# Two decoder layers with windowed attention, causal convolution, feed-forward and gated embedding

A Trainium2 kernel in Tile, and a series of changes to it. Each change is traced through the code, then its result is given.

The kernel first records every operation of two layers in a `Program`; `op` derives dependencies from overlapping boxes of the values that it reads and writes. `schedule` then simulates the five engines, picks ready operations by rank in `ORDER`, and gives each value that is not `fixed` a numbered slot of its kind (23 `hf`, 21 `pair`, eight PSUM banks and so on). `emit` issues the operations in the resulting `order`; each SBUF slot is a tag with one buffer, so a tile waits until the previous tile of its tag is released. Products with the weights split both operands into a rounded part and a remainder and accumulate three products per 128-row block in PSUM. Scalar, Vector and GpSimd do the softmax, normalisation, convolution and splitting, and DMA issued from `sync` moves weights, state and results.

## The inputs

The reference program's inputs, by name, type and shape:

~~~text
x_prompt: float32 [1, 512, 1024]
x_sample: float32 [8, 4, 1024]
p_prompt: float32 [2, 1, 512, 256]
p_sample: float32 [2, 8, 4, 256]
cache_k: float32 [2, 8, 128, 2, 64]
cache_v: float32 [2, 8, 128, 2, 64]
state_conv: float32 [2, 8, 30, 512]
g_mix: float32 [2, 1024]
w_in: float32 [2, 1024, 1792]
sinks: float32 [2, 8]
w_dw: float32 [2, 31, 512]
b_dw: float32 [2, 512]
ln_g: float32 [2, 512]
ln_b: float32 [2, 512]
w_pw2: float32 [2, 512, 512]
g_attn_out: float32 [2, 512]
g_conv_out: float32 [2, 512]
w_o: float32 [2, 1024, 1024]
g_ffn: float32 [2, 1024]
w_up: float32 [2, 1024, 4096]
w_down: float32 [2, 4096, 1024]
g_ple: float32 [2, 1024]
w_ple_gate: float32 [2, 1024, 1024]
w_ple: float32 [2, 256, 1024]
g_final: float32 [1024]
~~~

## The kernel

This version passes the check below.

~~~python
import heapq
from contextlib import ExitStack
import numpy as np
import concourse.bass as bass
import concourse.tile as tile
from concourse import mybir
F32 = mybir.dt.float32
F32R = mybir.dt.float32r
AF = mybir.ActivationFunctionType
ALU = mybir.AluOpType
AX = mybir.AxisListType
D = 1024
KD = D // 128
SEQ = 512
NB, NJ = 8, 4
NS = NB * NJ
T = SEQ + NS
HT = T // 2
L = 2
HD = 64
NH = 8
WIN = 128
CK = 31
HIST = CK - 1
DC = 512
EPS = 1e-6
NPAR = 168
US = HIST + SEQ
UW = US + NB * (HIST + NJ)
LD_IN, LD_PLE, LD_OA, LD_PW, LD_OC, LD_FFN, LD_GATE = 0, 14, 16, 20, 22, 26, 90
ORDER = ("st h u0 k v u1 q0 att0 q1 att1 u2 q2 att2 u3 q3 att3 satt ple an "
         "conv0 conv1 conv2 conv3 ln pw cn oc oa ffn gate").split()
SLOTS = {"pair": 21, "hf": 23, "raw": 3, "wh": 3, "wl": 3, "sm": 24, "bank": 8}
COLS = {"pair": 1088, "hf": T, "raw": 1024, "wh": 1024, "wl": 1024, "sm": 8}
RESERVE = {"pair": 3, "hf": 4, "sm": 6, "bank": 2}
KINDS = set(SLOTS) | {"bank2"}
class Val:
    def __init__(self, kind, shape, dt, name):
        self.kind, self.shape, self.dt, self.name = kind, tuple(shape), dt, name
        self.real = None
        self.slot = None
        self.acc = []
        self.users = 0
class Ap:
    def __init__(self, val, chain, p, idx):
        self.val, self.chain, self.p, self.idx = val, chain, p, idx
    def _new(self, step, p=None, idx=None):
        return Ap(self.val, self.chain + (step,), self.p if p is None else p, self.idx if idx is None else idx)
    def __getitem__(self, key):
        if not isinstance(key, tuple):
            key = (key,)
        k0 = key[0]
        p = range(self.p.start, self.p.stop)[k0]
        return self._new(("get", key), p, self.idx[key[1:]])
    def view(self, *dims):
        return self._new(("view", dims), None, self.idx.reshape(dims))
    def perm(self, *order):
        return self._new(("perm", order), None, self.idx.transpose(order))
    def f32(self):
        return self._new(("f32",))
    def unsq(self, axis):
        return self._new(("unsq", axis), None, np.expand_dims(self.idx, axis - 1))
    def bc(self, *shape):
        return self._new(("bc", shape))
    def win(self, n, w):
        return self._new(("win", n, w))
    def box(self):
        ext = max([s[1] + s[2] - 2 for s in self.chain if s[0] == "win"], default=0)
        return self.p.start, self.p.stop, int(self.idx.min()), int(self.idx.max()) + 1 + ext
    def real(self):
        r = self.val.real
        for s in self.chain:
            if s[0] == "get":
                r = r[s[1]]
            elif s[0] == "view":
                n = len(s[1])
                names = "abcdef"[:n]
                r = r.rearrange("p (" + " ".join(names) + ") -> p " + " ".join(names), **dict(zip(names, s[1])))
            elif s[0] == "perm":
                names = "abcdef"[:len(s[1])]
                r = r.rearrange("p " + " ".join(names) + " -> p " + " ".join(names[k] for k in s[1]))
            elif s[0] == "f32":
                r = r.bitcast(F32)
            elif s[0] == "unsq":
                r = r.unsqueeze(s[1])
            elif s[0] == "bc":
                r = r.to_broadcast(list(s[1]))
            elif s[0] == "win":
                d = list(r.ap)
                r = bass.AP(r.tensor, r.offset, d[:-1] + [[1, s[1]], [1, s[2]]])
        return r
def over(a, b):
    return a[0] < b[1] and b[0] < a[1] and a[2] < b[3] and b[2] < a[3]
class Op:
    __slots__ = ("eng", "calls", "dur", "prio", "deps", "outs", "vals", "allocs", "n", "succ", "ready", "end",
                 "start", "func", "lat", "bytes")
class Program:
    def __init__(self):
        self.ops = []
        self.base = 0
        self.seq = 0
        self.n = 0
    def sec(self, name, l=0):
        self.base = (l * len(ORDER) + ORDER.index(name)) * 100000
    def val(self, kind, shape, dt=F32, name="t"):
        self.n += 1
        v = Val(kind, shape, dt, f"{name}{self.n}")
        free = int(np.prod(shape[1:]))
        return Ap(v, (), range(0, shape[0]), np.arange(free).reshape(shape[1:]))
    def op(self, eng, calls, dur, func=None, nbytes=0):
        o = Op()
        o.eng, o.calls, o.dur, o.func, o.bytes = eng, calls, dur, func, nbytes
        o.prio = (self.base, self.seq)
        self.seq += 1
        deps = {}
        vals = {}
        for outs, ins in ((c[2], c[3]) for c in calls):
            for k, a in list(ins.items()) + list(outs.items()):
                if not isinstance(a, Ap):
                    continue
                v = a.val
                vals[id(v)] = v
                w = k in outs
                b = a.box()
                keep = []
                for (bb, ww, oo) in v.acc:
                    if oo is not o and (w or ww) and over(b, bb):
                        deps[id(oo)] = oo
                        if w and b[0] <= bb[0] and b[1] >= bb[1] and b[2] <= bb[2] and b[3] >= bb[3]:
                            continue
                    keep.append((bb, ww, oo))
                v.acc = keep
                if not (keep and keep[-1] == (b, w, o)):
                    v.acc.append((b, w, o))
        o.deps = list(deps.values())
        o.vals = list(vals.values())
        for v in o.vals:
            v.users += 1
        o.allocs = [v for v in o.vals if v.users == 1 and v.kind in KINDS]
        self.ops.append(o)
        return o
    def schedule(self):
        for o in self.ops:
            o.n = len(o.deps)
            o.succ = []
            o.ready = 0.0
        for o in self.ops:
            for d in o.deps:
                d.succ.append(o)
        free = {k: list(range(n)) for k, n in SLOTS.items()}
        left = {id(v): v.users for o in self.ops for v in o.vals}
        want = {k: [] for k in SLOTS}
        for o in self.ops:
            for v in o.allocs:
                heapq.heappush(want["bank" if v.kind == "bank2" else v.kind], (o.prio, id(v), v))
        engs = sorted({o.eng for o in self.ops})
        wait = {e: [] for e in engs}
        heap = {e: [] for e in engs}
        now = {e: 0.0 for e in engs}
        dma = 0.0
        table = None
        events = []
        order = []
        for o in self.ops:
            if o.n == 0:
                heapq.heappush(wait[o.eng], (0.0, o.prio, id(o), o))
        def can(o):
            need = {}
            new = [v for v in o.vals if v.slot is None and v.kind in KINDS]
            for v in new:
                k = "bank" if v.kind == "bank2" else v.kind
                need[k] = need.get(k, 0) + (2 if v.kind == "bank2" else 1)
            for k, n in need.items():
                fr = free[k]
                if len(fr) < n:
                    return False
                w = want[k]
                while w and w[0][2].slot is not None:
                    heapq.heappop(w)
                if w and w[0][0] < o.prio and len(fr) - n < RESERVE.get(k, 0):
                    return False
                if k == "bank" and any(v.kind == "bank2" for v in new):
                    if not any(b % 2 == 0 and b + 1 in fr for b in fr):
                        return False
            return True
        t = 0.0
        left_ops = len(self.ops)
        while left_ops:
            while events and events[0][0] <= t:
                _, _, o = heapq.heappop(events)
                for v in o.vals:
                    left[id(v)] -= 1
                    if left[id(v)] == 0 and v.slot is not None:
                        if v.kind == "bank2":
                            free["bank"] += [v.slot, v.slot + 1]
                        else:
                            free[v.kind].append(v.slot)
            progress = False
            for e in engs:
                w, h = wait[e], heap[e]
                while w and w[0][0] <= t:
                    _, p, i, o = heapq.heappop(w)
                    heapq.heappush(h, (p, i, o))
                if now[e] > t or not h:
                    continue
                skipped = []
                pick = None
                while h and len(skipped) < 40:
                    item = heapq.heappop(h)
                    if can(item[2]):
                        pick = item[2]
                        break
                    skipped.append(item)
                for s in skipped:
                    heapq.heappush(h, s)
                if pick is None:
                    continue
                o = pick
                for v in o.vals:
                    if v.slot is not None or v.kind not in KINDS:
                        continue
                    if v.kind == "bank2":
                        fr = free["bank"]
                        b = min(b for b in fr if b % 2 == 0 and b + 1 in fr)
                        fr.remove(b)
                        fr.remove(b + 1)
                        v.slot = b
                    elif v.kind == "bank":
                        fr = free["bank"]
                        lone = [b for b in fr if (b ^ 1) not in fr]
                        b = (lone or fr)[0]
                        fr.remove(b)
                        v.slot = b
                    else:
                        v.slot = free[v.kind].pop(0)
                o.start = t
                dur = o.dur
                if e == "act" and o.func is not None and o.func != table:
                    table = o.func
                    dur += 1.28
                now[e] = t + dur
                o.end = t + dur
                if e == "sp":
                    begin = max(t + 1.3, dma)
                    dma = begin + o.bytes / 360e3 + 0.05
                    o.end = dma + 1.2
                order.append(o)
                left_ops -= 1
                heapq.heappush(events, (o.end, id(o), o))
                for s in o.succ:
                    s.n -= 1
                    s.ready = max(s.ready, o.end + (0.0 if s.eng == e == "pe" else 0.13))
                    if s.n == 0:
                        heapq.heappush(wait[s.eng], (s.ready, s.prio, id(s), s))
                progress = True
            if progress:
                continue
            nxt = [events[0][0]] if events else []
            nxt += [w[0][0] for w in wait.values() if w and w[0][0] > t]
            nxt += [n for e, n in now.items() if n > t and heap[e]]
            if not nxt:
                raise RuntimeError("no operation can start")
            t = min(nxt)
        self.time = max(o.end for o in order)
        return order
class Kernel:
    def __init__(self, i, o):
        self.i, self.o = i, o
        self.pg = Program()
    def sb(self, kind, shape, dt=F32, name="t"):
        return self.pg.val(kind, shape, dt, name)
    def hf(self, cols=T, name="hf"):
        return self.sb("hf", [128, cols], F32, name)
    def fixed(self, shape, name, dt=F32):
        return self.sb("fixed", shape, dt, name)
    def act(self, out, in_, func, scale=1.0, bias=0.0, accum=None):
        n = in_.idx.size
        dur = n / 1200 + (0.052 if in_.val.kind.startswith("bank") else 0.093)
        ins, outs = {"in_": in_}, {"out": out}
        for k, v in (("scale", scale), ("bias", bias)):
            ins[k] = v
            if isinstance(v, Ap):
                dur += 0.093
        if accum is not None:
            outs["accum_out"] = accum
            dur += 0.093
        tab = {AF.Exp: "exp", AF.Sigmoid: "sig"}.get(func)
        self.pg.op("act", [("scalar", "activation", outs, dict(ins, func=func))], dur, tab)
    def tt(self, out, a, b, op, eng="dve"):
        n = out.idx.size
        dur = n / 960 + 0.069 if eng == "dve" else 0.147 + n * 0.00211
        self.pg.op(eng, [({"dve": "vector", "pool": "gpsimd"}[eng], "tensor_tensor", {"out": out},
                          {"in0": a, "in1": b, "op": op})], dur)
    def stt(self, out, a, s, b, op0, op1):
        dur = out.idx.size / 960 + (0.13 if isinstance(s, Ap) else 0.069)
        self.pg.op("dve", [("vector", "scalar_tensor_tensor", {"out": out},
                            {"in0": a, "scalar": s, "in1": b, "op0": op0, "op1": op1})], dur)
    def ts(self, out, a, s1, s2, op0, op1=None):
        ps = a.val.kind.startswith("bank")
        dur = out.idx.size / (960 if ps else 1920) + (0.13 if isinstance(s1, Ap) else 0.069)
        kw = {"in0": a, "scalar1": s1, "scalar2": s2, "op0": op0}
        if op1 is not None:
            kw["op1"] = op1
        self.pg.op("dve", [("vector", "tensor_scalar", {"out": out}, kw)], dur)
    def ttr(self, out, a, b, init, accum):
        self.pg.op("dve", [("vector", "tensor_tensor_reduce", {"out": out, "accum_out": accum},
                            {"in0": a, "in1": b, "scale": 1.0, "scalar": init, "op0": ALU.add, "op1": ALU.max})],
                   out.idx.size / 960 + 0.14)
    def reduce(self, out, a):
        self.pg.op("dve", [("vector", "tensor_reduce", {"out": out}, {"in_": a, "axis": AX.X, "op": ALU.add})],
                   a.idx.size / 960 + 0.069)
    def recip(self, out, a):
        self.pg.op("dve", [("vector", "reciprocal", {"out": out}, {"in_": a})], 0.1)
    def memset(self, a, v):
        self.pg.op("pool", [("gpsimd", "memset", {"ap": a}, {"constant": v})], 0.08 + a.idx.size / 1000)
    def pcopy(self, out, a):
        self.pg.op("pool", [("gpsimd", "tensor_copy", {"out": out}, {"in_": a})], 0.15 + a.idx.size / 600)
    def dma(self, out, in_):
        a = out if isinstance(out, Ap) else in_
        if isinstance(a, Ap):
            n = (a.p.stop - a.p.start) * a.idx.size * 4
        else:
            n = 0
        self.pg.op("sp", [("sync", "dma_start", {"out": out}, {"in_": in_})], 0.5, None, n)
    def mm(self, items):
        calls, dur = [], 0.0
        for out, lhsT, rhs, start, stop in items:
            n = out.idx.size
            if lhsT.val.dt == F32R:
                dur += max(n / 2400 + 0.0025, 0.025)
            else:
                dur += 4 * max(n / 2400 + 0.0005, 0.02)
            calls.append(("tensor", "matmul", {"out": out}, {"lhsT": lhsT, "rhs": rhs, "start": start, "stop": stop,
                                                             "skip_group_check": True}))
        self.pg.op("pe", calls, dur)
    def transpose(self, items):
        calls = [("tensor", "transpose", {"out": o}, {"in_": a, "identity": self.ident}) for o, a in items]
        self.pg.op("pe", calls, 0.108 * len(items))
    def ps2(self):
        return self.sb("bank2", [128, 1024], F32, "ps")
    def ps1(self):
        return self.sb("bank", [128, 512], F32, "pa")
    @staticmethod
    def halves(p):
        return p.view(2, 512)[:, :, 0:HT]
    @staticmethod
    def h2(a):
        return a.view(2, HT)
    def load(self, l, idx):
        raw = self.sb("raw", [128, 1024], F32, "raw")
        self.dma(raw, self.i["wall"][l, idx])
        return raw
    def weights(self, l, idx, m, k, eng="dve"):
        raw = self.load(l, idx)
        wh = self.sb("wh", [128, 1024], F32R, "wh")
        wl = self.sb("wl", [128, 1024], F32R, "wl")
        self.act(wh, raw, AF.Copy)
        self.tt(wl, raw, wh.f32(), ALU.subtract, eng)
        return [(wh.view(m, k, 128)[:, j], wl.view(m, k, 128)[:, j]) for j in range(m)]
    def group(self, w, acts):
        wh, wl = w
        pv = self.halves(self.ps2())
        n = len(acts)
        for k, a in enumerate(acts):
            it = []
            for lh, part in ((wh, 0), (wh, 1), (wl, 0)):
                for h in range(2):
                    it.append((pv[:, h, :], lh[:, k, :], a[:, part, h * HT:(h + 1) * HT],
                               k == 0 and lh is wh and part == 0, k == n - 1 and lh is wl))
            self.mm(it)
        return pv
    def split(self, src, g=None):
        p = self.sb("pair", [128, 2, T], F32R, "pr")
        if g is None:
            self.act(p[:, 0, :], src, AF.Copy)
            self.tt(p[:, 1, :], src, p[:, 0, :].f32(), ALU.subtract)
        else:
            self.act(p[:, 0, :], src, AF.Copy, scale=g)
            self.stt(p[:, 1, :], src, g, p[:, 0, :].f32(), ALU.mult, ALU.subtract)
        return p
    def sqsum(self, tiles, eng="dve"):
        s = None
        for a in tiles:
            q = self.hf()
            self.act(q, a, AF.Square)
            if s is None:
                s = q
            else:
                self.tt(s, s, q, ALU.add, eng)
        return s
    def rstd(self, s, n):
        q = self.ps1()
        it = [(q[:, t:t + 1], s[:, t * 128:(t + 1) * 128], self.ones[:, 0:1], True, True) for t in range(4)]
        it.append((q[:, 4:5], s[:, T - 128:T], self.ones[:, 0:1], True, True))
        self.mm(it)
        rs = self.sb("sm", [128, 8])
        self.ts(rs[:, 0:5], q[:, 0:5], 1.0 / n, EPS, ALU.mult, ALU.add)
        r2 = self.sb("sm", [128, 8])
        self.pg.op("pool", [("gpsimd", "tensor_tensor", {"out": r2[:, 0:5]},
                             {"in0": rs[:, 0:5], "in1": self.mhalf, "op": ALU.pow})], 1.15)
        dg = self.hf()
        self.tt(dg[:, 0:512].view(4, 128), self.ident.unsq(1).bc(128, 4, 128),
                r2[:, 0:4].unsq(2).bc(128, 4, 128), ALU.mult)
        self.ts(dg[:, 512:T], self.ident[:, 96:128], r2[:, 4:5], None, ALU.mult)
        q2 = self.halves(self.ps2())
        self.mm([(q2[:, h, :], self.ones, dg[:, h * HT:(h + 1) * HT], True, True) for h in range(2)])
        r = self.hf()
        self.act(self.h2(r), q2, AF.Copy)
        return r
    def softmax(self, segs, sinks, masks, whole):
        pg = self.pg
        n = len(segs)
        m = self.sb("sm", [128, 8])
        for j, (sv, pv) in enumerate(segs):
            self.ttr(pv, sv, masks[j], sinks[j], m[:, j:j + 1])
        ng = self.sb("sm", [128, 8])
        self.ts(ng[:, 0:n], m[:, 0:n], -1.0, None, ALU.mult)
        rs = self.sb("sm", [128, 8])
        for j, (sv, pv) in enumerate(segs):
            self.act(pv, pv, AF.Exp, bias=ng[:, j:j + 1], accum=rs[:, j:j + 1])
        e = self.sb("sm", [128, 8])
        if whole is not None:
            self.act(e[:, 0:n], ng[:, 0:n], AF.Exp, bias=whole)
        else:
            for j in range(n):
                self.act(e[:, j:j + 1], ng[:, j:j + 1], AF.Exp, bias=sinks[j])
        self.tt(rs[:, 0:n], rs[:, 0:n], e[:, 0:n], ALU.add)
        self.recip(rs[:, 0:n], rs[:, 0:n])
        for j, (sv, pv) in enumerate(segs):
            self.act(pv, pv, AF.Copy, scale=rs[:, j:j + 1])
    def record(self):
        i, o, pg = self.i, self.o, self.pg
        h2 = self.h2
        pg.sec("st")
        par = [self.fixed([128, NPAR], "par") for _ in range(L)]
        self.dma(par[0], i["par"][0])
        x = [self.fixed([128, T], "x") for _ in range(KD)]
        for k in range(KD):
            self.dma(x[k], i["xT"][:, k, :])
        def const(name, shape):
            t = self.fixed(shape, name)
            self.dma(t, i[name])
            return t
        pg.sec("u0")
        ident = self.ident = const("ident", [128, 128])
        cos = const("cos", [128, T])
        sin = const("sin", [128, T])
        self.dma(par[1], i["par"][1])
        maskp = const("maskp", [128, 256])
        masks = const("masks", [128, 160])
        sel = const("sel", [128, 4])
        gfin = const("gfin", [128, KD])
        self.ones = ones = self.fixed([128, 128], "ones")
        self.memset(ones, 1.0)
        self.mhalf = self.fixed([128, 5], "mhalf")
        self.memset(self.mhalf, -0.5)
        sinkp, sinks_ = [], []
        for l in range(L):
            t = self.fixed([128, NH], "sinkp")
            self.dma(t, bass.AP(i["sinks"].tensor, l * NH, [[0, 128], [1, NH]]))
            sinkp.append(t)
            s8 = self.fixed([128, 2, 4], "sel8")
            self.tt(s8, t.view(2, 4), sel.unsq(1).bc(128, 2, 4), ALU.mult)
            t = self.fixed([128, 2], "sinks")
            self.reduce(t, s8)
            sinks_.append(t)
        for l in range(L):
            def sec(name):
                pg.sec(name, l)
            P = par[l]
            g_mix, g_ffn, g_ple = P[:, 0:8], P[:, 8:16], P[:, 16:24]
            g_a, g_c, b_dw, ln_g, ln_b = (P[:, 24 + 4 * n:28 + 4 * n] for n in range(5))
            w_dw = P[:, 44:168].view(4, CK)
            sec("h")
            h = [self.split(x[k], g_mix[:, k:k + 1]) for k in range(KD)]
            R = self.rstd(self.sqsum(x), D)
            sec("u0")
            cosR, sinR = self.hf(), self.hf()
            self.tt(cosR, cos, R, ALU.mult, "pool")
            self.tt(sinR, sin, R, ALU.mult, "pool")
            def in_tile(m):
                return self.group(self.weights(l, LD_IN + m, 1, KD, "dve" if m < 4 else "pool")[0], h)
            U, cT = [], []
            for c in range(4):
                sec(f"u{c}")
                u = self.sb("pair", [128, UW], F32, "U")
                U.append(u)
                us = u[:, US:UW].view(NB, HIST + NJ)
                self.memset(u[:, 0:HIST], 0.0)
                self.dma(us[:, :, 0:HIST], i["stT"][l, c])
                za = in_tile(2 * c)
                zg = in_tile(2 * c + 1)
                t = self.hf()
                self.tt(h2(t), zg, h2(R), ALU.mult)
                self.act(t, t, AF.Sigmoid)
                a = self.hf()
                self.tt(h2(a), za, h2(R), ALU.mult)
                self.tt(u[:, HIST:US], a[:, 0:SEQ], t[:, 0:SEQ], ALU.mult)
                self.tt(us[:, :, HIST:], a[:, SEQ:T].view(NB, NJ), t[:, SEQ:T].view(NB, NJ), ALU.mult)
                self.dma(o["conv_p"][l, c], u[:, SEQ:US])
                self.dma(o["conv_s"][l, c], us[:, :, NJ:])
                sec(f"conv{c}")
                cc = self.hf()
                cT.append(cc)
                ac = self.ps1()
                self.act(ac, u[:, 0:SEQ], AF.Identity, scale=w_dw[:, c, 0:1], bias=b_dw[:, c:c + 1])
                for t in range(1, CK):
                    dst = ac if t < CK - 1 else cc[:, 0:SEQ]
                    self.stt(dst, u[:, t:t + SEQ], w_dw[:, c, t:t + 1], ac, ALU.mult, ALU.add)
                pr = self.sb("pair", [128, NB, NJ, CK], F32, "cs")
                self.tt(pr, us[:, :, 0:CK].win(NJ, CK), w_dw[:, c, :].unsq(1).unsq(1).bc(128, NB, NJ, CK),
                        ALU.mult, "pool")
                self.reduce(cc[:, SEQ:T].view(NB, NJ), pr)
                self.act(cc[:, SEQ:T], cc[:, SEQ:T], AF.Identity, bias=b_dw[:, c:c + 1])
            def rope(m, scale):
                z = in_tile(m)
                zc = self.hf()
                self.act(h2(zc), z, AF.Copy, scale=scale)
                zs = self.hf()
                for b in range(0, 128, 64):
                    self.dma(zs[b:b + 32, :], zc[b + 32:b + 64, :])
                    self.dma(zs[b + 32:b + 64, :], zc[b:b + 32, :])
                self.tt(zc, zc, cosR, ALU.mult)
                self.tt(zs, zs, sinR, ALU.mult)
                self.tt(zc, zc, zs, ALU.add)
                return zc
            sec("k")
            k32 = rope(8, 1.0)
            self.dma(o["kp"][l], k32[:, SEQ - WIN:SEQ])
            self.dma(o["ks_new"][l], k32[:, SEQ:T])
            sec("v")
            z = in_tile(9)
            v32 = self.hf()
            self.tt(h2(v32), z, h2(R), ALU.mult)
            self.dma(o["vp"][l], v32[:, SEQ - WIN:SEQ])
            self.dma(o["vs_new"][l], v32[:, SEQ:T])
            vt, vt2 = self.ps1(), self.ps1()
            self.transpose([(vt[:, b * 128:(b + 1) * 128], v32[:, b * 128:(b + 1) * 128]) for b in range(4)]
                           + [(vt2[0:NS, 0:128], v32[:, SEQ:T])])
            vpad = self.sb("pair", [128, 2, 4, 128], F32, "vpad")
            self.memset(vpad[:, 0, :, 64:128], 0.0)
            self.memset(vpad[:, 1, :, 0:64], 0.0)
            for g in range(2):
                c0 = slice(64 * g, 64 * g + 64)
                self.act(vpad[:, g, :, c0], vt.view(4, 128)[:, :, c0], AF.Copy)
            vn = self.hf(128)
            self.act(vn[0:NS, :], vt2[0:NS, 0:128], AF.Copy)
            qs = self.hf(128)
            qs4 = qs.view(NB, 4, NJ)
            aT = []
            for t in range(4):
                sec(f"q{t}")
                q32 = rope(10 + t, 0.125)
                self.pcopy(qs4[:, :, t, :], q32[:, SEQ:T].view(NB, NJ))
                sec(f"att{t}")
                at = self.hf()
                aT.append(at)
                oo = self.ps1()
                for g in range(2):
                    r = slice(64 * g, 64 * g + 64)
                    Pt = self.sb("pair", [128, 896], F32, "P")
                    segs = []
                    for n in range(4):
                        if n % 2 == 0:
                            S = self.ps1()
                        k0 = max(n * 128 - 128, 0)
                        w = (n + 1) * 128 - k0
                        sv = S[:, (n % 2) * 256:(n % 2) * 256 + w]
                        self.mm([(sv, q32[r, n * 128:(n + 1) * 128], k32[r, k0:k0 + w], True, True)])
                        p0 = max(2 * n - 1, 0) * 128
                        segs.append((sv, Pt[:, p0:p0 + w]))
                    sk = sinkp[l][:, 4 * g + t:4 * g + t + 1]
                    self.softmax(segs, [sk] * 4, [maskp[:, 128:256]] + [maskp] * 3, sk)
                    PT = self.sb("pair", [128, 896], F32, "PT")
                    for bp in range(2):
                        pt = self.ps1()
                        nn = 4 if bp == 0 else 3
                        it = []
                        for d in range(nn):
                            blk, n = bp * 2 + d // 2, bp * 2 + d // 2 + d % 2
                            src = 0 if n == 0 else 2 * n - 1 + (blk - n + 1)
                            it.append((pt[:, d * 128:(d + 1) * 128], Pt[:, src * 128:(src + 1) * 128]))
                        self.transpose(it)
                        self.act(PT[:, bp * 512:bp * 512 + nn * 128], pt[:, 0:nn * 128], AF.Copy)
                    for blk in range(4):
                        w = 128 if blk == 3 else 256
                        self.mm([(oo[:, blk * 128:blk * 128 + w], vpad[:, g, blk, :], PT[:, blk * 256:blk * 256 + w],
                                  g == 0 and blk == 0, g == 1 and blk == 3)])
                self.act(at[:, 0:SEQ], oo, AF.Copy)
            sec("satt")
            self.dma(o["ks_old"][l], i["ckT"][l, :, :, NJ:WIN])
            self.dma(o["vs_old"][l], i["cv"][l, NJ:WIN])
            ck = self.sb("pair", [128, NB, 128], F32, "ck")
            self.dma(ck, i["ckT"][l])
            cv = self.sb("pair", [128, NB, 128], F32, "cvt")
            self.dma(cv, i["cv"][l])
            st = [self.ps1(), self.ps1()]
            it = []
            for b in range(NB):
                cs = slice(b * 16, b * 16 + 16)
                for g in range(2):
                    r = slice(64 * g, 64 * g + 64)
                    it.append((st[g][:, cs], ck[r, b, :], qs[r, cs], True, True))
            self.mm(it)
            sts = self.hf(256).view(2, 128)
            for g in range(2):
                self.act(sts[:, g, :], st[g][:, 0:128], AF.Copy)
            Ps = self.hf(320).view(2, 160)
            segs = []
            for g in range(2):
                r = slice(64 * g, 64 * g + 64)
                S = self.ps1()
                self.transpose([(S[:, 0:128], sts[:, g, :])])
                self.mm([(S[:, 128:160], qs[r, :], k32[r, SEQ:T], True, True)])
                segs.append((S[:, 0:160], Ps[:, g, :]))
            self.softmax(segs, [sinks_[l][:, g:g + 1] for g in range(2)], [masks] * 2, None)
            pt, pt2 = self.ps1(), self.ps1()
            self.transpose([(pt[:, g * 128:(g + 1) * 128], Ps[:, g, 0:128]) for g in range(2)]
                           + [(pt2[0:NS, g * 128:(g + 1) * 128], Ps[:, g, 128:160]) for g in range(2)])
            pc = self.hf(256)
            self.act(pc, pt[:, 0:256], AF.Copy)
            pn = self.hf(256)
            self.act(pn[0:NS, :], pt2[0:NS, 0:256], AF.Copy)
            oo = self.ps1()
            it = [(oo[:, 0:256], vn[0:NS, :], pn[0:NS, :].view(2, NB, 16).perm(1, 0, 2), True, False)]
            for b in range(NB):
                it.append((oo[:, b * 32:(b + 1) * 32], cv[:, b, :], pc.view(2, NB, 16)[:, :, b, :], False, b == NB - 1))
            self.mm(it)
            ov = oo[:, 0:256].view(NB, 2, 4, NJ)
            for g in range(2):
                r = slice(64 * g, 64 * g + 64)
                for t in range(4):
                    self.act(aT[t][r, SEQ:T].view(NB, NJ), ov[r, :, g, t, :], AF.Copy)
            sec("ple")
            pa = []
            for k in range(2):
                raw = self.hf()
                self.dma(raw, i["pT"][l, :, k, :])
                pa.append(self.split(raw))
            pp = []
            for q in range(2):
                for w in self.weights(l, LD_PLE + q, 4, 2, "pool"):
                    pv = self.group(w, pa)
                    t = self.hf()
                    self.act(h2(t), pv, AF.Copy)
                    pp.append(t)
            sec("an")
            Ra = self.rstd(self.sqsum(aT), 512)
            aa = []
            for t in range(4):
                a = self.hf()
                self.stt(a, aT[t], g_a[:, t:t + 1], Ra, ALU.mult, ALU.mult)
                aa.append(self.split(a))
            sec("oa")
            for q in range(4):
                for m, w in enumerate(self.weights(l, LD_OA + q, 2, 4, "pool")):
                    pv = self.group(w, aa)
                    xm = h2(x[2 * q + m])
                    self.tt(xm, pv, xm, ALU.add)
            sec("ln")
            mu = self.halves(self.ps2())
            for c in range(4):
                self.mm([(mu[:, hh, :], ones, cT[c][:, hh * HT:(hh + 1) * HT], c == 0, c == 3) for hh in range(2)])
            for c in range(4):
                self.stt(h2(cT[c]), mu, -1.0 / DC, h2(cT[c]), ALU.mult, ALU.add)
            Rl = self.rstd(self.sqsum(cT), DC)
            sa = []
            for c in range(4):
                t = self.hf()
                self.tt(t, cT[c], Rl, ALU.mult)
                y = self.hf()
                self.act(y, t, AF.Identity, scale=ln_g[:, c:c + 1], bias=ln_b[:, c:c + 1])
                self.act(t, y, AF.Sigmoid)
                self.tt(t, t, y, ALU.mult)
                sa.append(self.split(t))
            sec("pw")
            cn = []
            for q in range(2):
                for w in self.weights(l, LD_PW + q, 2, 4, "pool"):
                    pv = self.group(w, sa)
                    t = self.hf()
                    self.act(h2(t), pv, AF.Copy)
                    cn.append(t)
            sec("cn")
            ca = [self.split(cn[c], g_c[:, c:c + 1]) for c in range(4)]
            Rc = self.rstd(self.sqsum(cn), DC)
            sec("oc")
            for q in range(4):
                for m, w in enumerate(self.weights(l, LD_OC + q, 2, 4, "pool")):
                    pv = self.group(w, ca)
                    t = self.hf()
                    self.tt(h2(t), pv, h2(Rc), ALU.mult)
                    xm = x[2 * q + m]
                    self.tt(xm, t, xm, ALU.add)
            sec("ffn")
            h = [self.split(x[k], g_ffn[:, k:k + 1]) for k in range(KD)]
            R = self.rstd(self.sqsum(x), D)
            for c in range(4):
                hid = []
                for m in range(8):
                    pv = self.group(self.weights(l, LD_FFN + 16 * c + m, 1, KD)[0], h)
                    t = self.hf()
                    self.stt(h2(t), pv, 0.0, h2(R), ALU.max, ALU.mult)
                    self.act(t, t, AF.Square)
                    hid.append(self.split(t))
                for m in range(8):
                    pv = self.group(self.weights(l, LD_FFN + 16 * c + 8 + m, 1, KD)[0], hid)
                    xm = h2(x[m])
                    self.tt(xm, pv, xm, ALU.add)
            sec("gate")
            h = [self.split(x[k], g_ple[:, k:k + 1]) for k in range(KD)]
            R = self.rstd(self.sqsum(x), D)
            for m in range(8):
                pv = self.group(self.weights(l, LD_GATE + m, 1, KD)[0], h)
                t = self.hf()
                self.tt(h2(t), pv, h2(R), ALU.mult)
                self.act(t, t, AF.Sigmoid)
                self.tt(t, t, pp[m], ALU.mult)
                self.tt(x[m], x[m], t, ALU.add)
        R = self.rstd(self.sqsum(x), D)
        for k in range(KD):
            y = self.hf()
            self.stt(y, x[k], gfin[:, k:k + 1], R, ALU.mult, ALU.mult)
            self.dma(o["y"][k], y)
    def emit(self, tc, order):
        nc = tc.nc
        with ExitStack() as ctx:
            fix = ctx.enter_context(tc.tile_pool(name="fix", bufs=1))
            pool = ctx.enter_context(tc.tile_pool(name="slots", bufs=1))
            pp = ctx.enter_context(tc.tile_pool(name="psum", bufs=1, space=bass.MemoryType.PSUM))
            ctx.enter_context(tc.manual_schedule())
            banks = [pp.tile([128, 1024], F32, name=f"psum{b}") for b in range(4)]
            def place(v):
                if v.kind == "fixed":
                    v.real = fix.tile(list(v.shape), v.dt, tag=v.name, name=v.name)
                elif v.kind == "bank2":
                    v.real = banks[v.slot // 2]
                elif v.kind == "bank":
                    v.real = banks[v.slot // 2][:, (v.slot % 2) * 512:(v.slot % 2) * 512 + 512]
                else:
                    free = int(np.prod(v.shape[1:]))
                    t = pool.tile([128, COLS[v.kind]], v.dt, tag=f"{v.kind}{v.slot}", name=v.name)
                    t = t[:, 0:free]
                    if len(v.shape) > 2:
                        names = "abcd"[:len(v.shape) - 1]
                        t = t.rearrange("p (" + " ".join(names) + ") -> p " + " ".join(names),
                                        **dict(zip(names, v.shape[1:])))
                    v.real = t
            def real(a):
                return a.real() if isinstance(a, Ap) else a
            for o in order:
                for v in o.vals:
                    if v.real is None:
                        place(v)
                for eng, method, outs, ins in o.calls:
                    getattr(getattr(nc, eng), method)(**{k: real(a) for k, a in {**outs, **ins}.items()})
                for v in o.vals:
                    v.users -= 1
                    if v.users == 0:
                        v.real = None
def build(tc, i, o):
    k = Kernel(i, o)
    k.record()
    order = k.pg.schedule()
    build.time = k.pg.time
    k.emit(tc, order)
OUTS = {
    "y": (KD, 128, T), "kp": (L, 128, WIN), "vp": (L, 128, WIN), "conv_p": (L, 4, 128, HIST),
    "ks_old": (L, 128, NB, WIN - NJ), "ks_new": (L, 128, NS), "vs_old": (L, WIN - NJ, NB, 128),
    "vs_new": (L, 128, NS), "conv_s": (L, 4, 128, NB, HIST),
}
def feat(a, n):
    return np.ascontiguousarray(a.reshape(n, 128, -1).transpose(1, 0, 2))
def vec(a):
    return a.reshape(-1, 128).T
def prep(inp):
    a = {k: np.asarray(v) for k, v in inp.items()}
    perm = np.array([(g * 4 + t) * HD + d for t in range(4) for g in range(2) for d in range(HD)])
    out = {}
    xall = np.concatenate([a["x_prompt"].reshape(SEQ, D), a["x_sample"].reshape(NS, D)], 0)
    out["xT"] = feat(xall.T, KD)
    out["pT"] = np.stack([feat(np.concatenate([a["p_prompt"][l].reshape(SEQ, -1),
                                               a["p_sample"][l].reshape(NS, -1)], 0).T, 2) for l in range(L)])
    loads = []
    for l in range(L):
        tiles = []
        def cols(w):
            k, m = w.shape[0] // 128, w.shape[1] // 128
            return w.reshape(k, 128, m, 128).transpose(2, 1, 0, 3).reshape(m, 128, k * 128)
        def packed(w, per):
            c = cols(w)
            return c.reshape(-1, per, 128, c.shape[2]).transpose(0, 2, 1, 3).reshape(c.shape[0] // per, 128, -1)
        w = a["w_in"][l]
        wi = cols(np.concatenate([w[:, 0:512][:, perm], w[:, 512:]], 1))
        tiles += [wi[n] for c in range(4) for n in (6 + c, 10 + c)] + [wi[4], wi[5]] + [wi[n] for n in range(4)]
        tiles += list(packed(a["w_ple"][l], 4))
        wo = a["w_o"][l]
        tiles += list(packed(wo[0:512][perm], 2))
        tiles += list(packed(a["w_pw2"][l], 2))
        tiles += list(packed(wo[512:], 2))
        up, dn = cols(a["w_up"][l]), a["w_down"][l]
        for c in range(4):
            tiles += list(up[8 * c:8 * c + 8])
            tiles += list(cols(dn[1024 * c:1024 * (c + 1)]))
        tiles += list(cols(a["w_ple_gate"][l]))
        loads.append(np.stack(tiles))
    out["wall"] = np.stack(loads)
    out["ckT"] = np.ascontiguousarray(a["cache_k"].transpose(0, 3, 4, 1, 2).reshape(L, 128, NB, WIN))
    out["cv"] = np.ascontiguousarray(a["cache_v"].transpose(0, 2, 1, 3, 4).reshape(L, WIN, NB, 128))
    out["stT"] = np.ascontiguousarray(a["state_conv"].transpose(0, 3, 1, 2).reshape(L, 4, 128, NB, HIST))
    out["par"] = np.stack([np.concatenate(
        [vec(a["g_mix"][l]), vec(a["g_ffn"][l]), vec(a["g_ple"][l]), vec(a["g_attn_out"][l][perm]),
         vec(a["g_conv_out"][l]), vec(a["b_dw"][l]), vec(a["ln_g"][l]), vec(a["ln_b"][l]),
         a["w_dw"][l].T.reshape(4, 128, CK).transpose(1, 0, 2).reshape(128, 4 * CK)], 1) for l in range(L)])
    out["sinks"] = np.ascontiguousarray(a["sinks"])
    out["gfin"] = np.ascontiguousarray(vec(a["g_final"]))
    half = HD // 2
    f4 = np.float32
    inv = (f4(1.0) / np.power(f4(10000.0), np.arange(half, dtype=f4) / f4(half))).astype(f4)
    pos = np.concatenate([np.arange(SEQ), np.tile(2048 + np.arange(NJ), NB)]).astype(f4)
    ang = (inv[:, None] * pos[None, :]).astype(f4).astype(np.float64)
    c, s = np.cos(ang).astype(f4), np.sin(ang).astype(f4)
    out["cos"] = np.concatenate([c, c, c, c], 0)
    out["sin"] = np.concatenate([-s, s, -s, s], 0)
    out["ident"] = np.eye(128, dtype=f4)
    q, k = np.arange(128)[:, None], np.arange(128)[None, :]
    out["sel"] = (np.arange(128)[:, None] // 4 % 4 == np.arange(4)[None, :]).astype(f4)
    neg = f4(-1e30)
    out["maskp"] = np.where(np.concatenate([k >= q, k <= q], 1), f4(0), neg).astype(f4)
    b, j = np.arange(128)[:, None] // 16, np.arange(128)[:, None] % 4
    n = np.arange(NS)[None, :]
    out["masks"] = np.where(np.concatenate([k >= j, (n // 4 == b) & (n % 4 <= j)], 1), f4(0), neg).astype(f4)
    return out
def post(r):
    y = r["y"].reshape(D, T)
    def win(w):
        return np.ascontiguousarray(w.transpose(0, 2, 1)).reshape(L, -1, 2, HD)
    kp = win(r["kp"]).reshape(L, 1, WIN, 2, HD)
    vp = win(r["vp"]).reshape(L, 1, WIN, 2, HD)
    kn = win(r["ks_new"]).reshape(L, NB, NJ, 2, HD)
    vn = win(r["vs_new"]).reshape(L, NB, NJ, 2, HD)
    ko = r["ks_old"].transpose(0, 2, 3, 1).reshape(L, NB, WIN - NJ, 2, HD)
    vo = r["vs_old"].transpose(0, 2, 1, 3).reshape(L, NB, WIN - NJ, 2, HD)
    cp = r["conv_p"].reshape(L, DC, HIST).transpose(0, 2, 1).reshape(L, 1, HIST, DC)
    cs = r["conv_s"].reshape(L, DC, NB, HIST).transpose(0, 2, 3, 1)
    c = np.ascontiguousarray
    return (c(y[:, 0:SEQ].T).reshape(1, SEQ, D), c(y[:, SEQ:].T).reshape(NB, NJ, D), kp, vp, c(cp),
            np.concatenate([ko, kn], 2), np.concatenate([vo, vn], 2), c(cs))
def kernel(**inputs):
    import concourse.bacc as bacc
    from concourse.bass_utils import run_bass_kernel_spmd
    arrays = prep(inputs)
    nc = bacc.Bacc("TRN2", target_bir_lowering=False, num_devices=1)
    ins = {k: nc.dram_tensor(k, v.shape, mybir.dt.from_np(v.dtype), kind="ExternalInput").ap() for k, v in arrays.items()}
    outs = {k: nc.dram_tensor("out_" + k, s, F32, kind="ExternalOutput").ap() for k, s in OUTS.items()}
    with tile.TileContext(nc) as tc:
        build(tc, ins, outs)
    r = run_bass_kernel_spmd(nc, [arrays], core_ids=[0]).results[0]
    return post({k: r["out_" + k] for k in OUTS})
~~~

## The check

Each version is built for the chip and then run in the instruction-level simulator with its race detector on. The run must end, and the outputs must be finite and agree with the reference within bounds. A version can fail by a data race (a PSUM bank conflict among them), a semaphore race, a deadlock, NaN or inf, wrong values, a read of memory that it has not written, or a refusal by the build. The simulator fills memory that was never written with NaN and refuses most reads of bytes that still belong to an earlier tile. Tile gives a tile its slot at its first write; tiles of one tag take their slots in the order in which the code first writes them, while other ready work may be reordered; a deadlock over slots is found when the kernel is built.

## Change 1, to the kernel above

~~~diff
--- before.py
+++ after.py
@@ -183,6 +183,8 @@
                     if not any(b % 2 == 0 and b + 1 in fr for b in fr):
                         return False
             return True
+        win = 8192 / 2400
+        hot, wend, busy = False, win, {}
         t = 0.0
         left_ops = len(self.ops)
         while left_ops:
@@ -238,6 +240,18 @@
                 if e == "act" and o.func is not None and o.func != table:
                     table = o.func
                     dur += 1.28
+                if e == "pe":
+                    while wend <= t:
+                        b = busy.pop(round(wend / win), 0.0)
+                        hot = b > 0.9 * win or (hot and b > 0.05 * win)
+                        wend += win
+                    if not hot:
+                        dur *= 2
+                    a, z = t, t + dur
+                    while a < z:
+                        n = int(a / win + 1e-9) + 1
+                        busy[n] = busy.get(n, 0.0) + min(z, n * win) - a
+                        a = n * win
                 now[e] = t + dur
                 o.end = t + dur
                 if e == "sp":
~~~

The scheduler now models the matmul engine's clock, doubling a `pe` operation's duration while a windowed busy count says the engine is cold. Two things are to be checked: whether `schedule` under the new times still reaches an order in which every operation obtains its slots, and whether the added `while` loops over `wend` and `a` always terminate and leave dependencies and slot releases keyed to `o.end` consistent.

`can`, `RESERVE` and the hand-out loop are untouched; only `dur` of `pe` operations changes. A slot returns to `free` once all users of its value have left `events`, so they already stand in `order`, and the next value takes it at its first placed operation. Every wait in the emitted code points backward, whatever the durations, and no circle can form.

Placement does not stall either. Eight `h`, eight `U` and two `vpad` hold 18 of 21 pairs, and the projections that free `h` take no further pair. In `ffn`, eight `h`, eight `hid`, layer 1's four `U` and its `vpad` fill all 21. `sp` stops after 40 refused items, which keeps it from layer 1's `ck` until the third chunk holds its eight `hid`, and the last chunk's up-projections free `h` without taking a pair. At `satt` the long-lived `hf` tiles are `k32`, `vn`, `qs`, four `aT`, four `cT` and eight `pp`: 19 of 23. Four remain for `sts`, `Ps`, `pc` and `pn`.

`wend` rises by `win`, about 3.41, until it passes `t`. `a` becomes `n * win` with `n` one above `int(a / win + 1e-9)`, so it rises each trip and reaches `z`. `now[e]` and `o.end` take the final `dur`, and both release events and `s.ready` read `o.end`.

Verdict: it passes the check.

Result: the version passed the check.

## Change 2, to the kernel above

~~~diff
--- before.py
+++ after.py
@@ -179,7 +179,7 @@
                     heapq.heappop(w)
                 if w and w[0][0] < o.prio and len(fr) - n < RESERVE.get(k, 0):
                     return False
-                if k == "bank" and any(v.kind == "bank2" for v in new):
+                if k == "bank" and any(v.kind == "bank2" for v in o.allocs):
                     if not any(b % 2 == 0 and b + 1 in fr for b in fr):
                         return False
             return True
@@ -216,9 +216,7 @@
                 if pick is None:
                     continue
                 o = pick
-                for v in o.vals:
-                    if v.slot is not None or v.kind not in KINDS:
-                        continue
+                for v in o.allocs:
                     if v.kind == "bank2":
                         fr = free["bank"]
                         b = min(b for b in fr if b % 2 == 0 and b + 1 in fr)
~~~

Slots are now handed out only to the values in `o.allocs`, and the even-pair test in `can` consults that list too, while the slot counts still come from `new`. Two things are to be checked: whether the operation recorded first for each value is also the first one scheduled to touch it, and whether every `bank2` value reaches `min(...)` with a free even pair.

In `record`, `cc` is first written by the `stt` with t = 30 into `cc[:, 0:SEQ]`, which therefore lists it in `o.allocs`. `self.reduce(cc[:, SEQ:T].view(NB, NJ), pr)` writes columns 512 to 543, so `over` finds no dependency between the two. That `stt` ends a serial chain of 30, and in a 0.13 gap of the chain Vector takes the `reduce`. It enters `order` with `cc` slotless and receives nothing. For c = 3 the `stt` later takes the slot that `vn` returns after `satt`.

Every `ps2` value is first written in both halves by one `mm`, and all later accesses overlap it, so `min(...)` finds its even pair.

`emit` places `cc` at the `reduce`, ahead of the `satt` matmul that reads `vn`. The tag has one buffer, so the `reduce` waits for `vn`, `vn` for that matmul, the matmul for `pn`, `pn` for `Ps`, and `Ps` for the `satt` `recip` on Vector. That stands behind the `reduce`, and the Trainium skill's page "PSUM — Partial Sum Buffer" calls this queue strict FIFO. The circle is closed.

Verdict: it deadlocks.

Result: the version deadlocked.

~~~text
DeadlockException: Deadlock detected!
Tile hf103_1584 (needed by I-1585, InstTensorReduce from kernel.py::754) is waiting for a slot of tag 'hf19' of pool 'slots' (bufs=1); all of that tag's slots are held by hf120_529.
Tile raw387_1755 (needed by I-1756, InstDMACopy from kernel.py::754) is waiting for a slot of tag 'raw0' of pool 'slots' (bufs=1); all of that tag's slots are held by raw366_1335.
If the tiles on a line above must be live at the same time, raise bufs= for their tag or give some of them another tag.
  line 854, in kernel: with tile.TileContext(nc) as tc:
~~~

## Change 3, to the kernel above

~~~diff
--- before.py
+++ after.py
@@ -33,7 +33,6 @@
 SLOTS = {"pair": 21, "hf": 23, "raw": 3, "wh": 3, "wl": 3, "sm": 24, "bank": 8}
 COLS = {"pair": 1088, "hf": T, "raw": 1024, "wh": 1024, "wl": 1024, "sm": 8}
 RESERVE = {"pair": 3, "hf": 4, "sm": 6, "bank": 2}
-KINDS = set(SLOTS) | {"bank2"}
 class Val:
     def __init__(self, kind, shape, dt, name):
         self.kind, self.shape, self.dt, self.name = kind, tuple(shape), dt, name
@@ -136,7 +135,7 @@
         o.vals = list(vals.values())
         for v in o.vals:
             v.users += 1
-        o.allocs = [v for v in o.vals if v.users == 1 and v.kind in KINDS]
+        o.allocs = [v for v in o.vals if v.users == 1 and v.kind in SLOTS or v.users == 1 and v.kind == "bank2"]
         self.ops.append(o)
         return o
     def schedule(self):
@@ -152,7 +151,7 @@
         want = {k: [] for k in SLOTS}
         for o in self.ops:
             for v in o.allocs:
-                heapq.heappush(want["bank" if v.kind == "bank2" else v.kind], (o.prio, id(v), v))
+                heapq.heappush(want["bank" if v.kind == "bank2" else v.kind], (o.prio, id(o), o))
         engs = sorted({o.eng for o in self.ops})
         wait = {e: [] for e in engs}
         heap = {e: [] for e in engs}
@@ -160,14 +159,14 @@
         dma = 0.0
         table = None
         events = []
+        done = set()
         order = []
         for o in self.ops:
             if o.n == 0:
                 heapq.heappush(wait[o.eng], (0.0, o.prio, id(o), o))
         def can(o):
             need = {}
-            new = [v for v in o.vals if v.slot is None and v.kind in KINDS]
-            for v in new:
+            for v in o.allocs:
                 k = "bank" if v.kind == "bank2" else v.kind
                 need[k] = need.get(k, 0) + (2 if v.kind == "bank2" else 1)
             for k, n in need.items():
@@ -175,11 +174,11 @@
                 if len(fr) < n:
                     return False
                 w = want[k]
-                while w and w[0][2].slot is not None:
+                while w and id(w[0][2]) in done:
                     heapq.heappop(w)
                 if w and w[0][0] < o.prio and len(fr) - n < RESERVE.get(k, 0):
                     return False
-                if k == "bank" and any(v.kind == "bank2" for v in new):
+                if k == "bank" and any(v.kind == "bank2" for v in o.allocs):
                     if not any(b % 2 == 0 and b + 1 in fr for b in fr):
                         return False
             return True
@@ -216,9 +215,7 @@
                 if pick is None:
                     continue
                 o = pick
-                for v in o.vals:
-                    if v.slot is not None or v.kind not in KINDS:
-                        continue
+                for v in o.allocs:
                     if v.kind == "bank2":
                         fr = free["bank"]
                         b = min(b for b in fr if b % 2 == 0 and b + 1 in fr)
@@ -233,6 +230,7 @@
                         v.slot = b
                     else:
                         v.slot = free[v.kind].pop(0)
+                done.add(id(o))
                 o.start = t
                 dur = o.dur
                 if e == "act" and o.func is not None and o.func != table:
@@ -754,10 +752,6 @@
                         place(v)
                 for eng, method, outs, ins in o.calls:
                     getattr(getattr(nc, eng), method)(**{k: real(a) for k, a in {**outs, **ins}.items()})
-                for v in o.vals:
-                    v.users -= 1
-                    if v.users == 0:
-                        v.real = None
 def build(tc, i, o):
     k = Kernel(i, o)
     k.record()
~~~

`KINDS` goes away, `can` and the slot hand-out both work from `o.allocs`, `want` holds operations retired through `done`, and `emit` no longer clears `v.real`. Two things are to be checked: whether tiles of one tag pass on their slots correctly while `v.real` stays set, and whether no operation touches a value such as `cc` or `U` before the operation listing it in `o.allocs` is scheduled.

Each `Val` is placed once, and the removed lines cleared `v.real` only after its last user. A tile's release follows its accesses, so this alters no slot.

Only `ttr` j = 0 lists `Pt`; j = 1 to 3 write other columns, list nothing, and pass `can` always. Eight `h` and, per layer, four `U` and one `vpad`, whose memsets depend on nothing, hold 18 of 21 pairs. `Pt` of t = 0, g = 0 takes one more and its `PT` heads `want`, so `RESERVE` refuses j = 0 of t = 1, g = 0 while a sibling enters `order`. That `Pt` gets its slot later: the one `PT` has returned. `cc` has the same gap, but `pr` is refused a pair until `h` is freed, so attention is first.

In `emit` that `Pt` occupies the slot before `PT`. Scalar's copy into `PT` waits for its release, which needs its `Exp`s, hence `ng` and j = 0, all ordered later. The `Exp`s stand behind the copy in Scalar's queue, strict FIFO by the Trainium skill's page "PSUM — Partial Sum Buffer". Vector's `ttr` of t = 1, g = 1 waits likewise on t = 0's `Pt`.

Verdict: it deadlocks.

Result: the version deadlocked.

~~~text
DeadlockException: Deadlock detected!
Tile raw266_1010 (needed by I-1011, InstDMACopy from kernel.py::754) is waiting for a slot of tag 'raw0' of pool 'slots' (bufs=1); all of that tag's slots are held by raw97_737.
Tile P168_898 (needed by I-900, InstCustomDveAnt from kernel.py::754) is waiting for a slot of tag 'pair18' of pool 'slots' (bufs=1); all of that tag's slots are held by P130_809.
Tile PT137_913 (needed by I-914, InstActivation from kernel.py::754) is waiting for a slot of tag 'pair19' of pool 'slots' (bufs=1); all of that tag's slots are held by P158_882.
If the tiles on a line above must be live at the same time, raise bufs= for their tag or give some of them another tag.
  line 850, in kernel: with tile.TileContext(nc) as tc:
~~~

## Change 4, to the kernel above

~~~diff
--- before.py
+++ after.py
@@ -136,7 +136,7 @@
         o.vals = list(vals.values())
         for v in o.vals:
             v.users += 1
-        o.allocs = [v for v in o.vals if v.users == 1 and v.kind in KINDS]
+        o.allocs = [v for v in o.vals if v.users == 1 and v.kind in SLOTS or v.users == 1 and v.kind == "bank2"]
         self.ops.append(o)
         return o
     def schedule(self):
@@ -152,7 +152,7 @@
         want = {k: [] for k in SLOTS}
         for o in self.ops:
             for v in o.allocs:
-                heapq.heappush(want["bank" if v.kind == "bank2" else v.kind], (o.prio, id(v), v))
+                heapq.heappush(want["bank" if v.kind == "bank2" else v.kind], (o.prio, id(o), o))
         engs = sorted({o.eng for o in self.ops})
         wait = {e: [] for e in engs}
         heap = {e: [] for e in engs}
@@ -160,6 +160,7 @@
         dma = 0.0
         table = None
         events = []
+        done = set()
         order = []
         for o in self.ops:
             if o.n == 0:
@@ -175,7 +176,7 @@
                 if len(fr) < n:
                     return False
                 w = want[k]
-                while w and w[0][2].slot is not None:
+                while w and id(w[0][2]) in done:
                     heapq.heappop(w)
                 if w and w[0][0] < o.prio and len(fr) - n < RESERVE.get(k, 0):
                     return False
@@ -216,9 +217,7 @@
                 if pick is None:
                     continue
                 o = pick
-                for v in o.vals:
-                    if v.slot is not None or v.kind not in KINDS:
-                        continue
+                for v in o.allocs:
                     if v.kind == "bank2":
                         fr = free["bank"]
                         b = min(b for b in fr if b % 2 == 0 and b + 1 in fr)
@@ -233,6 +232,7 @@
                         v.slot = b
                     else:
                         v.slot = free[v.kind].pop(0)
+                done.add(id(o))
                 o.start = t
                 dur = o.dur
                 if e == "act" and o.func is not None and o.func != table:
@@ -754,10 +754,6 @@
                         place(v)
                 for eng, method, outs, ins in o.calls:
                     getattr(getattr(nc, eng), method)(**{k: real(a) for k, a in {**outs, **ins}.items()})
-                for v in o.vals:
-                    v.users -= 1
-                    if v.users == 0:
-                        v.real = None
 def build(tc, i, o):
     k = Kernel(i, o)
     k.record()
~~~

Slots are handed out from `o.allocs`, `want` tracks operations through `done`, and `emit` stops clearing `v.real`, while `can` still counts slotless values through `new`. Two things are to be checked: whether every value has its slot by the time any operation using it is placed in `order`, and whether `want` entries, including repeated ones for one operation, still compare and retire properly.

The chain into `cc[:, 0:SEQ]` has 30 `stt`s of 0.66 plus 0.13, about 24 µs, and only its last one lists `cc` in `o.allocs`. The `reduce` into `cc[:, SEQ:T]` touches other columns and needs only `pr`, about 2.2 µs of GpSimd work. `can` counts `cc` through `new` and demands a free `hf`, but the hand-out gives the `reduce` none. It therefore enters `order` slotless; for c = 3 the slot chosen later is the one `vn` gives back.

`want` entries hold a unique `seq` in `o.prio`. Two entries of one operation, as for `vt` and `vt2`, are identical element by element, so no `Op` is ordered against another, and both retire by `id(o) in done`. This place holds, and each value is placed only once without the clearing.

At emission the `reduce` waits for the slot of `vn`. `vn` is read by the `satt` matmul, which needs `pn`, then `Ps`, then `recip` on Vector, queued behind the `reduce` in a strict FIFO (the Trainium skill, "PSUM — Partial Sum Buffer"). Neither can move.

Verdict: it deadlocks.

Result: the version deadlocked.

~~~text
DeadlockException: Deadlock detected!
Tile hf103_1584 (needed by I-1585, InstTensorReduce from kernel.py::756) is waiting for a slot of tag 'hf19' of pool 'slots' (bufs=1); all of that tag's slots are held by hf120_529.
Tile raw387_1755 (needed by I-1756, InstDMACopy from kernel.py::756) is waiting for a slot of tag 'raw0' of pool 'slots' (bufs=1); all of that tag's slots are held by raw366_1335.
If the tiles on a line above must be live at the same time, raise bufs= for their tag or give some of them another tag.
  line 852, in kernel: with tile.TileContext(nc) as tc:
~~~

## Change 5, to the kernel above

~~~diff
--- before.py
+++ after.py
@@ -28,7 +28,7 @@
 US = HIST + SEQ
 UW = US + NB * (HIST + NJ)
 LD_IN, LD_PLE, LD_OA, LD_PW, LD_OC, LD_FFN, LD_GATE = 0, 14, 16, 20, 22, 26, 90
-ORDER = ("st h u0 k v u1 q0 att0 q1 att1 u2 q2 att2 u3 q3 att3 satt ple an "
+ORDER = ("st h u0 k v u1 q0 q1 u2 q2 u3 q3 att0 att1 att2 att3 satt an ln ple oa pw cn "
          "conv0 conv1 conv2 conv3 ln pw cn oc oa ffn gate").split()
 SLOTS = {"pair": 21, "hf": 23, "raw": 3, "wh": 3, "wl": 3, "sm": 24, "bank": 8}
 COLS = {"pair": 1088, "hf": T, "raw": 1024, "wh": 1024, "wl": 1024, "sm": 8}
~~~

`ORDER` is rearranged so that the projections precede attention and several later sections rank ahead of `conv0` to `conv3`, with some names now listed twice. Two things are to be checked: whether `schedule` can always start some operation within `SLOTS` and `RESERVE` under the new ranks, and whether the order of updates to `x` rests on dependencies recorded in `op` and not on `ORDER`.

Weight loads depend on nothing, so `sp` issues them in rank order and no `pp` starts before the load of `q3`. Until then `R`, `cosR`, `sinR`, `k32`, `v32`, `vn`, `qs`, four `q32`, four `cT` and two `pT` loads make 17 `hf`, leaving six for `zs`, `t` and `a`; `sp` stops after 40 refused items and does not yet reach layer 1's `ck`, `cv` and `pT`. Later `ln`, `pw` and `cn` outrank the convolutions that feed them, so a convolution must leave `RESERVE` free. All other sections ahead finish without it. Then eight `pp` and three `cc` leave 12 `hf`; eight `U` and layer 1's `vpad` leave 12 pairs; three `ac` leave five banks. Taking one of each respects 4, 3 and 2. In `ffn`, eight `h`, eight `hid`, layer 1's four `U` and its `vpad` fill all 21 pairs; the limit of 40 keeps `sp` from layer 1's `ck` until the third chunk holds its eight `hid`, and the last chunk's up-projections free `h` without taking a pair. Slots pass on only after all users are in `order`, so emitted waits point backward.

`sec` uses `ORDER.index`, the first hit, and 34 names keep layer 0 below layer 1. This sets only `o.prio`. `op` compares boxes in recorded order: the `oa` add to `x` is recorded before the `oc` add on the same columns and lands in its `deps`, and `ffn` reads `x` after both.

Verdict: it passes the check.

Result: the version passed the check.

## Change 6, to the kernel above

~~~diff
--- before.py
+++ after.py
@@ -179,7 +179,7 @@
                     heapq.heappop(w)
                 if w and w[0][0] < o.prio and len(fr) - n < RESERVE.get(k, 0):
                     return False
-                if k == "bank" and any(v.kind == "bank2" for v in new):
+                if k == "bank" and any(v.kind == "bank2" for v in o.allocs):
                     if not any(b % 2 == 0 and b + 1 in fr for b in fr):
                         return False
             return True
~~~

The even-pair test in `can` now looks for a `bank2` value in `o.allocs` instead of among the slotless values in `new`. Two things are to be checked: whether `min(...)` in the hand-out loop always finds a free even bank with its neighbour, and whether each `bank2` value made by `ps2` is first scheduled by the same `mm` operation that first recorded it.

A `bank2` value takes two banks, and the hand-out loop finds them by `min(b for b in fr if b % 2 == 0 and b + 1 in fr)`. `can` runs directly before on the same `free` list. No `mm` that opens a `ps2` value opens another bank value, so nothing removes a bank between test and `min(...)`. The pair is there whenever the operation listing the value in `o.allocs` is also the one that finds it slotless.

`ps2` is called in `group`, in `rstd` and for `mu`. In `group` the `mm` for k = 0 writes columns 0 to 271 and 512 to 783; each later k writes the same boxes, so `over` makes it depend on the first. `q2` is filled by one `mm`, and `mu` by four on the same boxes. Readers take views over both halves and depend on the writers. No other operation precedes the first recorded one, so for `bank2` the lists `new` and `o.allocs` agree at every call. Values such as `S` or `cc` still draw their slots through `o.vals` at their first placed operation, so emitted waits point backward.

Verdict: it passes the check.

Result: the version passed the check.
